# A change to a kernel

A Trainium2 kernel in raw Bass. Each change is traced through the code before it is run; then its result is given, and at the end why.

## The inputs

From the reference program:

~~~python
D_MODEL = 1024
BATCH = 1
SEQ = 256
DEPTH = 1
DEC_BATCH = 8
DEC_SEQ = 4
PAST_LEN = 2048
PAGE_SIZE = 128
D_RNN = D_MODEL
N_GATE_BLOCKS = 8
GATE_BLOCK = D_RNN // N_GATE_BLOCKS
CONV_A_WIDTH = 4
RG_C = 8.0
D_CONF = D_MODEL
CONF_WIDTH = 31
N_EXPERTS = 32
TOP_K = 4
D_EXPERT = D_MODEL
SWIGLU_LIMIT = 7.0
SWIGLU_ALPHA = 1.702
EPS = 1e-6
D_IN = D_RNN + 2 * D_CONF + 2 * D_MODEL
kernel_name = 'hawk_conformer_moe_parallel_step'
_drawn_inputs = setup_inputs
def setup_inputs(seed: int = 0) -> dict:
    key = jax.random.key(seed)
    ks = jax.random.split(key, 40)
    f32 = jnp.float32
    nrm = lambda k, shape, s: jax.random.normal(k, shape, f32) * s
    L = DEPTH
    lam_u = jax.random.uniform(ks[10], (L, D_RNN), f32, minval=0.9, maxval=0.999)
    lam_s = lam_u ** (1.0 / RG_C)
    return {
        'x_prompt': nrm(ks[0], (BATCH, SEQ, D_MODEL), 1.0),
        'x_sample': nrm(ks[1], (DEC_BATCH, DEC_SEQ, D_MODEL), 1.0),
        'state_conv_a': nrm(ks[2], (L, DEC_BATCH, CONV_A_WIDTH - 1, D_RNN), 1.0),
        'state_h': nrm(ks[3], (L, DEC_BATCH, D_RNN), 0.5),
        'state_conf': nrm(ks[4], (L, DEC_BATCH, CONF_WIDTH - 1, D_CONF), 0.5),
        'g_mix': 1.0 + nrm(ks[5], (L, D_MODEL), 0.02),
        'w_in': nrm(ks[6], (L, D_MODEL, D_IN), D_MODEL ** -0.5),
        'w_conv_a': nrm(ks[7], (L, CONV_A_WIDTH, D_RNN), CONV_A_WIDTH ** -0.5),
        'b_conv_a': nrm(ks[8], (L, D_RNN), 0.02),
        'w_rg_a': nrm(ks[9], (L, N_GATE_BLOCKS, GATE_BLOCK, GATE_BLOCK), GATE_BLOCK ** -0.5),
        'b_rg_a': nrm(ks[11], (L, D_RNN), 0.02),
        'w_rg_x': nrm(ks[12], (L, N_GATE_BLOCKS, GATE_BLOCK, GATE_BLOCK), GATE_BLOCK ** -0.5),
        'b_rg_x': nrm(ks[13], (L, D_RNN), 0.02),
        'rg_lambda': jnp.log(lam_s) - jnp.log1p(-lam_s),
        'w_conf_dw': nrm(ks[14], (L, CONF_WIDTH, D_CONF), CONF_WIDTH ** -0.5),
        'b_conf_dw': nrm(ks[15], (L, D_CONF), 0.02),
        'g_conf_ln': 1.0 + nrm(ks[16], (L, D_CONF), 0.02),
        'b_conf_ln': nrm(ks[17], (L, D_CONF), 0.02),
        'w_conf_pw': nrm(ks[18], (L, D_CONF, D_MODEL), D_CONF ** -0.5),
        'b_conf_pw': nrm(ks[19], (L, D_MODEL), 0.02),
        'w_out': nrm(ks[20], (L, D_MODEL, D_MODEL), D_MODEL ** -0.5),
        'g_ffn': 1.0 + nrm(ks[21], (L, D_MODEL), 0.02),
        'w_router': nrm(ks[22], (L, D_MODEL, N_EXPERTS), D_MODEL ** -0.5),
        'b_router': nrm(ks[23], (L, N_EXPERTS), 0.01),
        'w_gate': nrm(ks[24], (L, N_EXPERTS, D_MODEL, D_EXPERT), D_MODEL ** -0.5),
        'b_gate': nrm(ks[25], (L, N_EXPERTS, D_EXPERT), 0.02),
        'w_up': nrm(ks[26], (L, N_EXPERTS, D_MODEL, D_EXPERT), D_MODEL ** -0.5),
        'b_up': nrm(ks[27], (L, N_EXPERTS, D_EXPERT), 0.02),
        'w_down': nrm(ks[28], (L, N_EXPERTS, D_EXPERT, D_MODEL), D_EXPERT ** -0.5),
        'b_down': nrm(ks[29], (L, N_EXPERTS, D_MODEL), 0.02),
        'g_final': 1.0 + nrm(ks[30], (D_MODEL,), 0.02),
    }
def setup_inputs(seed=0):
    import zlib
    import numpy as np
    out = dict(_drawn_inputs(seed))
    spreads = {}
    factors = {'b_rg_a': 12.833,
     'b_conf_ln': 3.131,
     'b_router': 3.109,
     'b_gate': 6.605,
     'b_up': 8.0,
     'b_down': 6.285,
     'g_final': 21.28,
     'b_rg_x': 5.056}
    for name, (base, spread) in spreads.items():
        noise = np.random.default_rng([zlib.crc32(name.encode()), seed]).standard_normal(out[name].shape)
        drawn = base * np.exp(spread * noise) if base else spread * noise
        out[name] = __import__('jax').numpy.asarray(drawn.astype(out[name].dtype))
    for name, factor in factors.items():
        out[name] = (out[name] * factor).astype(out[name].dtype)
    return out
~~~

## The kernel

This version passes the check below. Parts that the changes do not touch are left out, as marked.

~~~python
from contextlib import ExitStack
import numpy as np
import concourse.bass as bass
from concourse import mybir
from concourse.alu_op_type import AluOpType as ALU
ACT = mybir.ActivationFunctionType
F32 = mybir.dt.float32
BF16 = mybir.dt.bfloat16
I32 = mybir.dt.int32
AX_X = mybir.AxisListType.X
P = 128
D = 1024
NT = D // P
T_P = 256
SEQS, STEPS = 8, 4
T_S = SEQS * STEPS
T = T_P + T_S
TILES = 3
T_PAD = TILES * P
KA, KC = 4, 31
HA, HC = KA - 1, KC - 1
# ... lines 22 to 28 left out
SLOTS = 6
KQ = NT // 2
# ... lines 31 to 33 left out
AHEAD = 5
TILE_ORDER = (2, 0, 1)
BK_GU, BK_D, BK_X, BK_SEL, BK_HT, BK_OUT = 0, 2, 3, 4, 5, 6
BANKS = 7
OUT_BANKS = (BK_OUT, BK_GU, BK_SEL)
# ... lines 39 to 47 stand in the diff
    jobs += [(f"ga{c}", "a") for c in range(4)]
    jobs += [(f"ga{c}", "a") for c in range(4, NT)]
    jobs += [("gb0", "a"), ("gb1", "a"), ("mean", "v")]
    jobs += [(f"gb{c}", "a") for c in (2, 3, 4)]
    jobs += [("var", "v")]
    for c in range(NT):
        if c == 3:
            jobs += [("gb5", "a")] + [(f"st{h}", "a") for h in range(2)]
        jobs += [(f"r{c}", "a"), (f"i{c}", "a")]
    jobs += [("gb6", "a"), ("gb7", "a")]
    jobs += [(f"pw{c}", "v") for c in range(NT)]
    jobs += [(f"ho{h}", "a") for h in range(2)]
    jobs += [(n, "v") for n in ("out2", "out00", "ht2a", "ht2b", "out01", "logits2", "ht0a", "ht0b", "out10", "logits0",
                                "ht1a", "out11", "ht1b", "logits1", "rank")]
    return jobs
JOBS = mixer_jobs()
JOB = {name: j for j, (name, _) in enumerate(JOBS)}
def emptied_before(j, who):
    return sum(w == who for _, w in JOBS[:j + 1])
def build(nc, A, O):
    with ExitStack() as ctx:
        def sb(name, shape, dt=F32):
            return ctx.enter_context(nc.sbuf_tensor(name, shape, dt))
        def sem(name):
            return ctx.enter_context(nc.semaphore(name))
        ring = sb("ring", [P, SLOTS, SLOT])
# ... lines 74 to 78 left out
        g_mix = sb("g_mix_c", [P, NT])
        g_ffn = sb("g_ffn_c", [P, NT])
        ident = sb("ident", [P, P])
        ones = sb("ones", [P, P])
# ... lines 83 to 89 left out
        h0 = sb("h0", [P, NT, SEQS])
# ... lines 91 to 107 left out
        TW = NT * T
        XA_W, VX_W = HA + T_P + SEQS * (HA + STEPS), HC + T_P + SEQS * (HC + STEPS)
        hn_w = take(TW)
        xa_w = take(NT * XA_W)
        vx_w = take(NT * VX_W)
        ga_w = take(2 * TW)
        vc_w = take(TW)
        xc_w = take(TW)
        ig_w = take(TW)
        sg_w = take(2 * T)
        def by_tile(w, n=T):
            return w[:, 0:NT * n].rearrange("p (c t) -> p c t", c=NT)
        hn = by_tile(hn_w)
        xa = by_tile(xa_w, XA_W)
        vx = by_tile(vx_w, VX_W)
        gate_a = by_tile(ga_w[:, 0:TW])
        gate_b = by_tile(ga_w[:, TW:2 * TW])
        vc = by_tile(vc_w)
        xc = by_tile(xc_w)
        ig = by_tile(ig_w)
        sg = sg_w.rearrange("p (b t) -> p b t", b=2)
        rt = by_tile(vx_w)
        aa = by_tile(xa_w)
        mt = by_tile(ig_w)
# ... lines 132 to 138 stand in the diff
        raw_bias = [ig_w[:, 0:D], ig_w[:, D:2 * D], ig_w[:, 0:D]]
        R_VS, R_XP = HC, HC + T_S
        R_XS = R_XP + HA
        N_NEW = R_XS + SEQS * HA
        new_cols = ig_w[:, D:D + NT * N_NEW].rearrange("p (c t) -> p c t", c=NT)
        silu = [vx_w[:, TW + c * T:TW + (c + 1) * T] for c in range(NT - 1)] + [sg_w[:, T:2 * T]]
        v_sum = xc_w[:, 2 * T_S * KC:2 * T_S * KC + T]
        v_sq = silu[0:NT - 1] + [sg_w[:, 0:T]]
# ... lines 147 to 158 left out
        hid_t = hid_t_w.rearrange("p (b k q s) -> p b k q s", b=2, k=KQ, q=2)
# ... lines 160 to 182 left out
        ps = ctx.enter_context(nc.psum_tensor("ps", [P, 8, 512], F32))
        def bank(j):
            return ps[:, j % BANKS, :]
        conv_ps = ps[:, BANKS, :].rearrange("p (n t) -> p n t", n=2)
        inv_ps = ps[:, BANKS, 0:T]
        s_x = [sem(f"x{i}_loaded") for i in range(TILES)]
        s_par = sem("params_loaded")
        s_sta = sem("conv_a_and_h_state_loaded")
        s_stc = sem("conf_state_loaded")
        s_va = sem("first_value_columns_loaded")
        s_gain = sem("g_mix_loaded")
        s_rt = sem("router_and_g_ffn_loaded")
        s_bias = [sem(f"{n}_bias_loaded") for n in ("gate", "up", "down")]
        s_part = sem("bias_parts_steps")
        s_btab = sem("bias_tables_ready")
        s_zrow = sem("spare_rows_cleared")
        s_gfin = sem("g_final_row_loaded")
# ... lines 200 to 207 left out
        landed = [sem(f"slot{s}_landed") for s in range(SLOTS)]
        used = sem("chunks_used")
        filled = sem("psum_filled")
        empt_a = sem("psum_emptied_by_scalar")
        empt_v = sem("psum_emptied_by_vector")
        s_zero = sem("zeros_ready")
# ... lines 214 to 216 left out
        ord_a = sem("scalar_order")
        s_sq = sem("squares_summed")
        s_ms = sem("mean_squares_ready")
        s_root = sem("roots_ready")
# ... lines 221 to 226 stand in the diff
        s_xc = sem("conv_a_steps")
        s_new = sem("new_columns_packed")
        s_store = sem("output_rows_stored")
        s_st = sem("new_conv_states_stored")
# ... lines 231 to 292 left out
        w_in = A["w_in"][0].rearrange("(p k) n -> p k n", k=NT)
# ... lines 294 to 316 left out
        BY_HALVES = range(SLOTS, 2 * SLOTS - 1)
        HALVED = [m for m in BY_HALVES if m != SHORT]
        def mix_landed(n):
            return 32 * (n // SLOTS + 1) - (16 if n % SLOTS == 0 else 0)
        def slot_of(m):
            return (MIX_CHUNKS + m) % SLOTS
        def landed_by(m0, e=0):
            n = MIX_CHUNKS + m0
            in_mixer = (MIX_CHUNKS - 1 - n % SLOTS) // SLOTS + 1
            held = 16 if n % SLOTS == 0 else 0
            apart = 16 if type(m0) is int and m0 >= N_CHUNKS and slot_of(m0) in (slot_of(N_CHUNKS - 2), slot_of(N_CHUNKS - 1)) else 0
            halved = 16 * sum(m <= m0 and slot_of(m) == slot_of(m0) for m in HALVED)
            return 32 * in_mixer + 16 * (n // SLOTS + 1 - in_mixer) + 16 * e - held - apart + halved
        LAST_FILL = ["vb1", "vb3", "vb5", "vb7", "xa3", "xa7", "ga3", "ga7", "gb3", "gb7", "pw7", "pw7", "out10", "out11"]
        EA = lambda name: emptied_before(JOB[name], "a")
        EV = lambda name: emptied_before(JOB[name], "v")
        CONV_MID = 2 * (KC // 2) + 4
        N_STORES, N_ST = 16 * 3, 16 * (SEQS + 3)
        N_CONV, N_XC = NT * (KC + 2), 2 * NT * KA
        def longest(eng):
            eng.wait_ge(s_cnt, 1)
            return eng.value_load(counts[0:1, E:E + 1], min_val=0, max_val=T)
        def more_pieces(eng, most, piece, before=None, after=None):
            with eng.If(most > CAP):
                done = eng.alloc_register("pieces_done")
                eng.reg_mov(done, 0)
                with eng.Fori(1, -(-T // CAP)) as r:
                    if before is not None:
                        before(r)
                    with eng.Fori(0, E) as e:
                        count = eng.value_load(counts[0:1, bass.ds(e, 1)], min_val=0, max_val=T)
# ... lines 348 to 352 left out
        with nc.Block() as block:
            @block.sync
            def _(sp):
                for i in range(2):
                    sp.dma_start(acc[:, i, :], A["x_prompt"][0, i * P:(i + 1) * P, :]).then_inc(s_x[i], 16)
                for n in range(MIX_CHUNKS):
                    if n == 2:
                        sp.dma_start(sta_rows[0:SEQS * HA, :], flat(A["state_conv_a"][0])).then_inc(s_sta, 16)
                        sp.dma_start(sta_rows[SEQS * HA:SEQS * KA, :], A["state_h"][0]).then_inc(s_sta, 16)
                        sp.dma_start(stc_rows[0:SEQS * HC // 2],
                                     flat(A["state_conf"][0]).rearrange("(h p) d -> p h d", h=2)).then_inc(s_stc, 16)
                    if n == 4:
                        for m, name in enumerate(("w_rg_a", "w_rg_x")):
                            sp.dma_start(w_rg[:, m], A[name][0].rearrange("n c d -> c n d")).then_inc(s_wrg, 16)
                        sp.dma_start(w_rt[:].rearrange("p (q k) e -> p q k e", q=2),
                                     A["w_router"][0].rearrange("(q p k) e -> p q k e", q=2, k=KQ)).then_inc(s_rt, 16)
                        sp.dma_start(b_rt[:], A["b_router"].to_broadcast([P, E])).then_inc(s_rt, 16)
                        sp.dma_start(g_ffn[:].rearrange("p (q k) -> p q k", q=2),
                                     A["g_ffn"][0].rearrange("(q p k) -> p q k", q=2, k=KQ)).then_inc(s_rt, 16)
                    if n >= SLOTS:
                        sp.wait_ge(filled, JOB[LAST_FILL[n - SLOTS]] + 1)
                    for h in range(2):
# ... lines 375 to 381 stand in the diff
                            sp.dma_start(dst, w_pw[:, k:k + 2, :]).then_inc(landed[n % SLOTS], 16)
                        else:
                            dst = slot_half(n, h).rearrange("p (k n) -> p k n", k=4)
                            cols = slice((n - 12) * 512, (n - 11) * 512)
                            sp.dma_start(dst, w_out[:, 4 * h:4 * h + 4, cols]).then_inc(landed[n % SLOTS], 16)
                def load(e, m, slot, kind, q):
                    src = (w_gate, w_up)[q // 2][e, q % 2] if kind == "gu" else w_down[e, q]
                    if type(m) is int and m in BY_HALVES:
                        sp.wait_ge(s_half, m - SLOTS + 1)
                        sp.dma_start(ring[:, slot, 0:HALF], src[:, 0:HALF]).then_inc(landed[slot], 16)
                        if m == SHORT:
                            return
                        sp.wait_ge(used, m - SLOTS + 1)
                        sp.dma_start(ring[:, slot, HALF:], src[:, HALF:]).then_inc(landed[slot], 16)
                        return
                    if type(m) is int and m < SLOTS:
                        sp.wait_ge(filled, JOB[LAST_FILL[MIX_CHUNKS - SLOTS + m]] + 1)
                    else:
                        sp.wait_ge(used, m - SLOTS + 1)
                    sp.dma_start(ring[:, slot, :], src).then_inc(landed[slot], 16)
# ... lines 402 to 405 left out
                def load_early(k):
                    sp.dma_start(early_down[k], w_down[EARLY, k // KQ, :, k % KQ * D:(k % KQ + 1) * D]).then_inc(s_early, 16)
                sp.wait_ge(empt_a, EA("st1"))
                sp.dma_start(flat(O[4][0]), st_rows[0:HC, :]).then_inc(s_st, 16)
                for s in range(SEQS):
                    sp.dma_start(O[7][0][s, HC - STEPS:, :], st_rows[R_VS + s * STEPS:R_VS + (s + 1) * STEPS, :]).then_inc(s_st, 16)
# ... lines 412 to 455 left out
                w_last = A["w_down"][0][E - 1].rearrange("(q p k) n -> q p k n", q=2, k=KQ)
                for c in range(2):
                    m = d_chunk(E - 1, c)
                    sp.wait_ge(used, m - SLOTS + 1)
                    for q in range(2):
                        here = (s_right, s_last)[q] if c else s_left
                        sp.dma_start(slot_half(MIX_CHUNKS + m, q).rearrange("p (k n) -> p k n", k=KQ),
# ... lines 463 to 467 left out
                for i in range(TILES):
                    sp.wait_ge(s_fin, i + 1)
                    dst = O[0][0, i * P:(i + 1) * P, :] if i < 2 else flat(O[1])
                    sp.dma_start(dst, h_tok[0:min(P, T - i * P), i, :]).then_inc(s_end, 16)
                sp.wait_ge(s_end, 48)
            @block.gpsimd
            def _(pool):
                pool.memset(ident[:], 0.0).then_inc(s_seed, 1)
                pool.memset(tri[:], 1.0).then_inc(s_seed, 1)
                pool.memset(ones[:], 1.0 / D).then_inc(s_const, 1)
                pool.memset(ones_h[:], 1.0).then_inc(s_const, 1)
                pool.wait_ge(s_seed, 1)
                pool.affine_select(out=ident[:], in_=ident[:], compare_op=ALU.not_equal, fill=1.0, base=0,
# ... lines 481 to 483 left out
                                   pattern=[[1, P]], channel_multiplier=-1).then_inc(s_const, 1)
                pool.iota(slot_no[:], [[1, CAP]], base=1, channel_multiplier=0,
                          allow_small_or_imprecise_dtypes=True).then_inc(s_const, 1)
                pool.wait_ge(s_const, 5)
# ... lines 488 to 498 stand in the diff
                        pool.dma_start(raw_bias[m][r * E:(r + 1) * E, :],
                                       A[("b_gate", "b_up", "b_down")[m]][0]).then_inc(s_bias[m], 16)
                def split_bias(m):
                    pool.wait_ge(s_bias[m], 48)
                    for s in range(3):
# ... lines 504 to 508 left out
                        ins.then_inc(s_part, 1)
                        pool.wait_ge(s_part, 4 * m + 2 * s + 1)
                        n -= E
                        pool.tensor_tensor(raw_bias[m][0:n, :], raw_bias[m][0:n, :], bias[0:n, m, :],
                                           ALU.subtract).then_inc(s_part, 1)
# ... lines 514 to 520 stand in the diff
                        pool.tensor_tensor(v, v, sg[:, cc % 2, T_P:].rearrange("p (s t) -> p s t", s=SEQS),
                                           ALU.mult).then_inc(s_v, 1)
                    if c == 0:
                        pool.wait_ge(empt_v, EV("par"))
                        pool.wait_ge(empt_a, EA("stc3"))
# ... lines 526 to 528 left out
                    for cc in (c, c + 1):
                        pool.wait_ge(s_v, 2 * cc + 2)
                        v = vx[:, cc, HC + T_P:].rearrange("p (s t) -> p s t", s=SEQS)
                        w = par[:, cc, W_DW:W_DW + KC].unsqueeze(1).to_broadcast([P, SEQS, KC])
                        for t in range(STEPS):
                            ins = pool.tensor_tensor(taps_s[:, cc % 2, :, t, :], v[:, :, t:t + KC], w, ALU.mult)
# ... lines 535 to 543 left out
                pool.dma_start(O[7][0][:, 0:HC - STEPS, :], A["state_conf"][0][:, STEPS:HC, :]).then_inc(s_store, 16)
                pool.wait_ge(s_v, 2 * NT)
                pool.tensor_copy(new_cols[:, :, 0:HC], vx[:, :, T_P:T_P + HC]).then_inc(s_new, 1)
                pool.tensor_copy(new_cols[:, :, R_VS:R_XP].rearrange("p c (s t) -> p c s t", s=SEQS),
                                 vx[:, :, HC + T_P:].rearrange("p c (s t) -> p c s t", s=SEQS)[:, :, :, HC:]).then_inc(s_new, 1)
                pool.wait_ge(empt_a, EA("xa7"))
                pool.tensor_copy(new_cols[:, :, R_XP:R_XS], xa[:, :, T_P:T_P + HA]).then_inc(s_new, 1)
                pool.tensor_copy(new_cols[:, :, R_XS:].rearrange("p c (s t) -> p c s t", s=SEQS),
                                 xa[:, :, HA + T_P:].rearrange("p c (s t) -> p c s t", s=SEQS)[:, :, :, STEPS:]).then_inc(s_new, 1)
# ... lines 553 to 563 left out
                pool.wait_ge(empt_a, EA("ho1"))
                pool.dma_start(O[3][0], st_h[0:1, :]).then_inc(s_store, 16)
                pool.dma_start(O[6][0], st_h[1:1 + SEQS, :]).then_inc(s_store, 16)
                pool.wait_ge(filled, JOB["ht2b"] + 1)
                pool.wait_ge(s_sq, TILES + 1)
                pool.wait_ge(s_low, 1)
                pool.dma_start(acc[T_S:T_S + 1, 2, :], A["g_final"].rearrange("(a d) -> a d", a=1)).then_inc(s_gfin, 16)
# ... lines 571 to 578 stand in the diff
                    act.wait_ge(filled, JOB[name] + 1)
                    return bank(JOB[name])
                def square(i, dst, sums):
                    act.activation(dst, acc[:, i, :], ACT.Square, accum_out=stat[:, sums + i:sums + i + 1]).then_inc(s_sq, 1)
                def root(i, n, means):
# ... lines 584 to 609 stand in the diff
                        z = empty("sta")[:, 0:NT * 32].rearrange("p (c r) -> p c r", c=NT)
                        act.copy(xa[:, :, HA + T_P:].rearrange("p c (s t) -> p c s t", s=SEQS)[:, :, :, 0:HA],
                                 z[:, :, 0:SEQS * HA].rearrange("p c (s t) -> p c s t", s=SEQS))
                        act.copy(h0[:], z[:, :, SEQS * HA:]).then_inc(empt_a, 1)
                        for i in range(4):
                            z = empty(f"stc{i}")
                            for h in range(2):
                                dst = vx[:, 2 * i + h, HC + T_P:].rearrange("p (s t) -> p s t", s=SEQS)[:, :, 0:HC]
                                ins = act.copy(dst, z[:, h * SEQS * HC:(h + 1) * SEQS * HC].rearrange("p (s t) -> p s t", s=SEQS))
                            ins.then_inc(empt_a, 1)
                for c in range(NT):
                    z = empty(f"xa{c}")
                    act.copy(xa[:, c, HA:HA + T_P], z[:, 0:T_P])
                    act.copy(xa[:, c, HA + T_P:].rearrange("p (s t) -> p s t", s=SEQS)[:, :, HA:],
                             z[:, T_P:T].rearrange("p (s t) -> p s t", s=SEQS)).then_inc(empt_a, 1)
                for c in range(4):
                    act.activation(gate_a[:, c, :], empty(f"ga{c}")[:, 0:T], ACT.Sigmoid).then_inc(empt_a, 1)
                for c in range(4, NT):
                    act.activation(gate_a[:, c, :], empty(f"ga{c}")[:, 0:T], ACT.Sigmoid).then_inc(empt_a, 1)
                def gate_b_tiles(cs):
                    for c in cs:
                        act.activation(gate_b[:, c, :], empty(f"gb{c}")[:, 0:T], ACT.Sigmoid).then_inc(empt_a, 1)
                gate_b_tiles((0, 1))
                act.wait_ge(empt_v, EV("mean"))
# ... lines 634 to 636 left out
                act.wait_ge(empt_v, EV("var"))
                act.activation(sg[:, 1, :], sg[:, 0, :], ACT.Sqrt).then_inc(s_root, 1)
                def silu_gates(cs):
                    for c in cs:
                        act.activation(silu[c], vc[:, c, :], ACT.Sigmoid, scale=par[:, c, G_LN:G_LN + 1],
                                       bias=par[:, c, B_LN:B_LN + 1]).then_inc(s_sil, 1)
                def recurrent_gates(cs):
                    for c in cs:
                        act.activation(rt[:, c, :], empty(f"r{c}")[:, 0:T], ACT.Sigmoid,
                                       bias=par[:, c, B_RA:B_RA + 1]).then_inc(empt_a, 1)
                        act.activation(ig[:, c, :], empty(f"i{c}")[:, 0:T], ACT.Sigmoid,
                                       bias=par[:, c, B_RX:B_RX + 1]).then_inc(empt_a, 1)
# ... lines 649 to 652 left out
                for h in range(2):
                    act.copy(st_rows[0:N_NEW, h * 512:(h + 1) * 512], empty(f"st{h}")[0:N_NEW, :]).then_inc(empt_a, 1)
# ... lines 655 to 662 left out
                act.wait_ge(empt_a, EA(f"i{NT - 1}"))
# ... lines 664 to 674 left out
                for h in range(2):
                    act.copy(st_h[0:1 + SEQS, h * 512:(h + 1) * 512], empty(f"ho{h}")[0:1 + SEQS, :]).then_inc(empt_a, 1)
# ... lines 677 to 686 left out
                for n, i in enumerate((2, 0)):
                    if i == 2:
                        act.wait_ge(s_rep, 1)
                    else:
                        act.wait_ge(empt_v, EV("out01"))
# ... lines 692 to 699 left out
                def raw_high(c):
                    act.copy(h_split[:, 0, 1, half(c)], acc[:, 1, half(c)]).then_inc(s_raw, 1)
                def raw_mid(c):
                    act.wait_ge(s_rawr, c + 1)
                    act.copy(h_split[:, 1, 1, half(c)], h_rest[:, half(c)]).then_inc(s_raw, 1)
                act.wait_ge(empt_v, EV("out10"))
# ... lines 706 to 708 left out
                act.wait_ge(empt_v, EV("out11"))
                raw_high(1)
                square_half(1, 13).then_inc(s_sq, 1)
# ... lines 712 to 719 left out
                act.copy(inv_b[:, 1, :], inv_r).then_inc(s_invb, 1)
# ... lines 721 to 728 left out
                def turned(k, b):
                    act.wait_ge(s_htp, k + 1)
                    act.copy(hid_t[:, b], ps[:, BK_HT, :].rearrange("p (k q s) -> p k q s", k=KQ, q=2)).then_inc(s_hts, 1)
                def sigmoid(k):
# ... lines 733 to 735 left out
                    act.activation(sig_e, g_e, ACT.Sigmoid, scale=ALPHA).then_inc(s_sig, 1)
                def selection(g):
                    act.wait_ge(s_stp, g + 1)
                    act.copy(sel_t, ps[:, BK_SEL, 0:T_PAD]).then_inc(s_sts, 1)
# ... lines 740 to 765 left out
                def gain_half(h):
                    act.wait_ge(s_gps, h + 1)
                    act.activation(g_fin[:, h * 512:(h + 1) * 512], ps[:, BK_X, :], ACT.Copy, scale=float(D)).then_inc(s_gsb, 1)
# ... lines 769 to 775 left out
                def last_output(c, halves, done):
                    act.wait_ge(used, d_chunk(E - 1, c) + 1)
                    for h in halves:
                        ins = act.copy(y_e[CAP:2 * CAP, c * 512 + h * 256:c * 512 + (h + 1) * 256],
                                       ps[h * CAP:(h + 1) * CAP, (BK_X, BK_D)[c], 0:256])
                    ins.then_inc(done, 1)
                act.activation(stat[:, 8 * TILES - 1:], ones[:, 0:1], ACT.Sqrt)
# ... lines 783 to 789 left out
                def last_square(i, c):
# ... lines 791 to 797 left out
                    if c == 1:
                        ins.then_inc(s_sq, 1)
# ... lines 800 to 811 left out
                def norm_again():
                    act.wait_ge(s_sum, 1)
                    for i in range(TILES):
                        square(i, h_tok[:, i, :], 0)
                        root(i, 3 * TILES + i + 1, 3)
                more_pieces(act, most, piece, after=norm_again)
            @block.tensor
            def _(pe):
                def fill(name):
                    j = JOB[name]
                    if j >= BANKS:
                        if emptied_before(j - BANKS, "a"):
                            pe.wait_ge(empt_a, emptied_before(j - BANKS, "a"))
                        if emptied_before(j - BANKS, "v"):
                            pe.wait_ge(empt_v, emptied_before(j - BANKS, "v"))
                    return bank(j)
                def turn(dst, src):
                    k = src.shape[0]
                    return nc.tensor.transpose(dst, src, ident[0:k, 0:k])
                pe.wait_ge(s_const, 6)
# ... lines 832 to 859 stand in the diff
                    pe.wait_ge(s_par, 160)
                    z = fill("par")
                    for c in range(NT):
                        ins = turn(z[:, c * N_PAR:(c + 1) * N_PAR], par_rows[0:N_PAR, c * P:(c + 1) * P])
                    ins.then_inc(filled, 1)
                def turn_states():
# ... lines 866 to 871 left out
                    rows = SEQS * HC // 2
                    for i in range(4):
                        z = fill(f"stc{i}")
                        for c in range(2):
                            for h in range(2):
                                src = stc_rows[0:rows, h, (2 * i + c) * P:(2 * i + c + 1) * P]
                                ins = turn(z[:, (2 * c + h) * rows:(2 * c + h + 1) * rows], src)
                        ins.then_inc(filled, 1)
                for n in range(4):
# ... lines 881 to 891 stand in the diff
                    for c in tiles:
                        n = n0 + c // 4
                        pe.wait_ge(landed[n % SLOTS], mix_landed(n))
                        w_in_job(f"{name}{c}", n, c % 4 // 2, c % 2)
# ... lines 896 to 900 left out
                nc.tensor.matmul(fill("mean")[:, 0:T], ones[:], v_sum, start=True, stop=True).then_inc(filled, 1)
# ... lines 902 to 904 left out
                nc.tensor.matmul(z[:, 0:T], ones[:], v_sq[0], start=True, stop=True).then_inc(filled, 1)
# ... lines 906 to 913 left out
                for c in range(NT):
# ... lines 915 to 918 left out
                    for m, name in enumerate(("r", "i")):
                        z = fill(f"{name}{c}")
                        nc.tensor.matmul(z[:, 0:T], w_rg[:, m, c, :], xc[:, c, :], start=True, stop=True).then_inc(filled, 1)
                w_in_block("gb", 8, (6, 7))
                for n in (10, 11):
                    pe.wait_ge(landed[n % SLOTS], mix_landed(n))
                pe.wait_ge(s_s, NT)
                w4 = [slot_half(10 + k // 4, k % 4 // 2).rearrange("p (k n) -> p k n", k=2)[:, k % 2] for k in range(NT)]
                for c in range(NT):
                    z = fill(f"pw{c}")
                    for k in range(NT):
                        ins = nc.tensor.matmul(z[:, 0:T], w4[k][:, c * P:(c + 1) * P], vc[:, k, :],
# ... lines 931 to 933 left out
                for h in range(2):
                    z = fill(f"ho{h}")
                    for c in range(4):
                        ins = turn(z[0:1 + SEQS, c * P:(c + 1) * P], xc[:, 4 * h + c, T_P - 1::STEPS])
                    ins.then_inc(filled, 1)
                for n in (12, 13):
                    pe.wait_ge(landed[n % SLOTS], mix_landed(n))
# ... lines 941 to 950 left out
                def keep_warm(z, n):
                    for _ in range(n):
                        nc.tensor.matmul(z[:, 0:P], ident[:], ident[:], start=True, stop=True)
# ... lines 954 to 959 left out
                def logits_half(i, h, z):
                    pe.wait_ge(empt_v, EV(f"ht{i}{'ab'[h]}"))
# ... lines 962 to 1069 left out
                def gate_up_chunk(b, q, slot, fill, bk=BK_GU, last=None, halves=False):
                    pe.wait_ge(landed[slot], fill)
# ... lines 1072 to 1115 left out
                def down_chunk(b, q, slot, fill, bk=BK_D):
                    pe.wait_ge(landed[slot], fill)
                    rows = [ring[:, slot, t * D:(t + 1) * D] for t in range(4)]
                    down_rows(b, 4 * q, rows, bk).then_inc(used, 1)
                def down(k, b, slots, fills, gathered=None):
                    for q in range(2):
# ... lines 1122 to 1128 left out
                        elif type(k) is int and (k, q) == (0, 1):
                            pe.wait_ge(s_fdr, 32)
                            pe.wait_ge(landed[slots[q]], fills[q])
# ... lines 1132 to 1162 left out
                pe.wait_ge(empt_v, EV("logits1"))
# ... lines 1164 to 1175 left out
                pe.wait_ge(empt_v, EV("rank"))
# ... lines 1177 to 1296 left out
            def _(dve):
# ... lines 1298 to 1302 left out
                def full(name):
                    dve.wait_ge(filled, JOB[name] + 1)
                    return bank(JOB[name])
                V = nc.vector
                for r in range(T_S, P, T_S):
                    V.memset(acc[r:r + T_S, 2, :], 0.0).then_inc(s_zero, 1)
                V.memset(xa[:, :, 0:HA], 0.0)
                V.memset(vx[:, :, 0:HC], 0.0)
                V.memset(lg[:, :, E:], -3.0e38)
                def mean_square(i, n, sums):
                    m = sums + 3 + i
                    dve.wait_ge(s_sq, n)
                    V.tensor_scalar(stat[:, m:m + 1], stat[:, m - 3:m - 2], 1.0 / D, EPS, ALU.mult, ALU.add).then_inc(s_ms, 1)
                def inverse(i, n, sums):
                    m = sums + 3 + i
                    dve.wait_ge(s_root, n if n <= TILES else n + 1)
                    link(V.reciprocal(stat[:, m + 6:m + 7], stat[:, m + 3:m + 4]))
                    return stat[:, m + 6:m + 7]
                def inverse_root(i, n, sums):
# ... lines 1322 to 1335 stand in the diff
                V.scalar_tensor_tensor(lamw[:, 0, :], lam, -1.0, lam, ALU.mult, ALU.max).then_inc(s_lam, 1)
                dve.wait_ge(s_lexp, 1)
                link(V.tensor_scalar(lamw[:, 2, :], lamw[:, 1, :], 2.0, None, ALU.add))
                link(V.reciprocal(lamw[:, 3, :], lamw[:, 2, :]))
# ... lines 1340 to 1349 left out
                def convolve(c, taps, hist, src, dst, w_row, b_row, done):
                    s4 = src[:, :, hist + T_P:].rearrange("p c (s t) -> p c s t", s=SEQS)
                    d4 = dst[:, :, T_P:].rearrange("p c (s t) -> p c s t", s=SEQS)
                    base = c * (2 * taps)
                    for j in range(taps):
                        for n in range(4):
                            cc = c + n % 2
                            w = par[:, cc, w_row + j:w_row + j + 1]
                            if n < 2:
                                x, y = src[:, cc, j:j + T_P], conv_ps[:, n, :]
                            else:
                                x, y = s4[:, cc, :, j:j + STEPS], d4[:, cc]
                            if j == 0:
                                V.tensor_scalar(y, x, w, par[:, cc, b_row:b_row + 1], ALU.mult, ALU.add).then_inc(done, 1)
                            else:
                                dve.wait_ge(done, base + (4 * (j - 1) + n + 1))
                                out = dst[:, cc, 0:T_P] if n < 2 and j == taps - 1 else y
                                V.scalar_tensor_tensor(out, x, w, y, ALU.mult, ALU.add).then_inc(done, 1)
                with dve.Fori(0, NT // 2) as half:
                    c = half * 2
                    dve.wait_ge(s_v, c * 2 + 4)
                    base = c * (KC + 2)
                    for j in range(KC):
                        past = 0
                        if j == KC // 2:
                            dve.wait_ge(s_tap, c + 2)
                            for n in range(2):
                                V.tensor_reduce(vc[:, c + n, T_P:].rearrange("p (s t) -> p s t", s=SEQS),
                                                taps_s[:, n], AX_X, ALU.add).then_inc(s_conv, 1)
                            for n in range(2):
                                dve.wait_ge(s_conv, base + (CONV_MID - 3 + n))
                                V.tensor_scalar(vc[:, c + n, T_P:], vc[:, c + n, T_P:], par[:, c + n, B_DW:B_DW + 1], None,
# ... lines 1382 to 1385 left out
                        for n in range(2):
                            w = par[:, c + n, W_DW + j:W_DW + j + 1]
                            x, y = vx[:, c + n, j:j + T_P], conv_ps[:, n, :]
                            if j == 0:
                                V.tensor_scalar(y, x, w, par[:, c + n, B_DW:B_DW + 1], ALU.mult, ALU.add).then_inc(s_conv, 1)
                            else:
                                dve.wait_ge(s_conv, base + (2 * (j - 1) + n + 1 + (past if j != KC // 2 else 0)))
                                z = vc[:, c + n, 0:T_P] if j == KC - 1 else y
                                V.scalar_tensor_tensor(z, x, w, y, ALU.mult, ALU.add).then_inc(s_conv, 1)
                    dve.wait_ge(s_conv, base + 2 * (KC + 2))
                dve.wait_ge(empt_a, EA("xa1"))
# ... lines 1397 to 1399 left out
                V.tensor_tensor(vc[:, :, :], vc[:, :, :], mean, ALU.subtract).then_inc(empt_v, 1)
                def convolve_a(c):
                    dve.wait_ge(empt_a, EA(f"xa{c + 1}"))
# ... lines 1403 to 1406 left out
                V.tensor_scalar(sg[:, 0, :], full("var")[:, 0:T], EPS, None, ALU.add).then_inc(empt_v, 1)
# ... lines 1408 to 1410 left out
                inv = sg[:, 0, :].unsqueeze(1).to_broadcast([P, NT, T])
                V.tensor_tensor(vc[:, :, :], vc[:, :, :], inv, ALU.mult).then_inc(s_ln, 1)
# ... lines 1413 to 1418 left out
                for h in range(2):
                    k = slice(4 * h, 4 * h + 4)
                    dve.wait_ge(empt_a, EA(f"i{4 * h + 3}"))
# ... lines 1422 to 1439 left out
                V.tensor_tensor_scan(xc_w, xa_w[:, 0:TW], ig_w, 0.0, ALU.mult, ALU.add).then_inc(s_hs, 1)
                dve.wait_ge(s_hs, 1)
                link(V.tensor_tensor(gate_a[:, :, :], gate_a[:, :, :], xc[:, :, :], ALU.mult))
                for c in range(NT):
                    V.scalar_tensor_tensor(mt[:, c, :], full(f"pw{c}")[:, 0:T], par[:, c, B_PW:B_PW + 1], gate_b[:, c, :],
                                           ALU.add, ALU.mult).then_inc(empt_v, 1)
                    dve.wait_ge(empt_v, EV(f"pw{c}"))
# ... lines 1447 to 1449 left out
                def complete(i, halves=(0, 1)):
                    if i == 2:
# ... lines 1452 to 1455 left out
                        ins.then_inc(empt_v, 1)
                        return
                    for h in halves:
                        a = acc[:, i, h * 512:(h + 1) * 512]
                        V.tensor_tensor(a, full(f"out{i}{h}"), a, ALU.add).then_inc(empt_v, 1)
                def repeat_samples():
                    dve.wait_ge(empt_v, EV("out2"))
# ... lines 1463 to 1468 left out
                def take_turned(i, h):
                    z = full(f"ht{i}{'ab'[h]}")[:, :].rearrange("p (k t) -> p k t", k=4)
                    V.tensor_copy(h_cm[:, i, 4 * h:4 * h + 4, :], z).then_inc(empt_v, 1)
# ... lines 1472 to 1489 left out
                def choose(n, i):
                    dve.wait_ge(s_hn, n + 1)
                    V.scalar_tensor_tensor(lg[:, i, 0:E], full(f"logits{i}")[:, 0:E], stat[:, 21 + i:22 + i], b_rt[:], ALU.mult,
                                           ALU.add).then_inc(empt_v, 1)
                    dve.wait_ge(empt_v, EV(f"logits{i}"))
# ... lines 1495 to 1539 left out
                dve.wait_ge(s_sq, 2 * TILES)
# ... lines 1541 to 1572 left out
                def take_pair(e, half):
                    dve.wait_ge(s_xg, e + (half + 1))
                    z = ps[:, BK_X, :].rearrange("p (k s) -> p k s", k=4)
                    ks = slice(4 * half, 4 * half + 4)
# ... lines 1577 to 1617 left out
                for h in (1, 0):
                    ks = slice(4 * h, 4 * h + 4)
# ... lines 1620 to 1628 left out
                V.tensor_copy(rnk2[:, :, :], rank[:, :, :]).then_inc(empt_v, 1)
                dve.wait_ge(empt_v, EV("rank"))
# ... lines 1631 to 1699 left out
                def last_mean(i):
                    dve.wait_ge(s_sq, 2 * TILES + i + 1)
# ... lines 1702 to 1713 left out
                def next_ranks(r):
                    dve.wait_ge(s_cnt, r)
                    V.tensor_scalar(rnk2[:, :, :], rnk2[:, :, :], -float(CAP), None, ALU.add).then_inc(s_cnt, 1)
# ... lines 1717 to 1761 left out
~~~

## The check

Each version is built for the chip and then run in the instruction-level simulator with its race detector on. The run must end, and the outputs must be finite and agree with the reference within bounds. A version can fail by a data race, a semaphore race, a deadlock, NaN or inf, wrong values, a read of memory that it has not written, or a refusal by the build. The simulator fills memory that was never written with NaN and refuses most reads of bytes that still belong to an earlier tile. The race detector takes semaphore waits and drains, with what follows from them, as order. Queue order serves between TensorE's matmuls and transposes, except in the row-tile case below; on another engine it does not order a compute instruction's write after an earlier compute instruction's read, whatever the distance. It also counts as data races, when nothing orders them, two engines on one PSUM bank and 32-partition quadrant, reads included; two matmuls from different row tiles of one tiling mode into one bank and quadrant; and two Pool instructions in which different Q7 cores both read or both write the same 16 partitions, the cores being counted from each operand's start partition. A wait on an engine's compute instruction covers its earlier compute instructions. Most reads of SBUF or PSUM bytes last written under another tensor's name are refused, padding included.

## Change 1, to the kernel above

~~~diff
--- before.py
+++ after.py
@@ -39,9 +39,10 @@
 def mixer_jobs():
     jobs = [(f"hn{k}", "v") for k in range(NT)]
     for c in range(NT):
-        jobs += [(f"va{c}", "a"), (f"vb{c}", "a")]
-        if c == 0:
+        jobs += [(f"va{c}", "v" if c == 0 else "a")]
+        if c == 1:
             jobs += [("par", "v")]
+        jobs += [(f"vb{c}", "v" if c == 0 else "a")]
         if c == 1:
             jobs += [("sta", "a")] + [(f"stc{i}", "a") for i in range(4)]
     jobs += [(f"xa{c}", "a") for c in range(NT)]
@@ -132,7 +133,8 @@
         taps_s = xc_w[:, 0:2 * T_S * KC].rearrange("p (b s t j) -> p b s t j", b=2, s=SEQS, t=STEPS)
         inv_diag = ga_w[:, 0:TILES * P].rearrange("p (i t) -> p i t", i=TILES)
         inv_all = ga_w[:, TILES * P:TILES * P + T]
-        junk = vc_w[:, 0:D]
+        junk = ga_w[:, TW:TW + D]
+        hraw = by_tile(vc_w)
         par_rows = xc_w[:, 0:D]
         sta_rows = xc_w[:, D:2 * D]
         stc_rows = ig_w[:, 0:2 * D].rearrange("p (h d) -> p h d", h=2)
@@ -221,6 +223,8 @@
         s_xn = sem("x_factors_on_diagonal")
         s_inv = sem("x_factors_spread")
         s_inv_sb = sem("x_factors_in_sbuf")
+        s_scl = sem("normed_tiles_ready")
+        s_sg0 = sem("first_gate_sigmoid_ready")
         s_v = sem("v_ready")
         s_conv = sem("conf_conv_steps")
         s_tap = sem("sample_tap_products_ready")
@@ -375,7 +379,11 @@
                         if n < 10:
                             c = w_in_cols(n, h)
                             dst = slot_half(n, h).rearrange("p (k n) -> p k n", k=NT)
-                            sp.dma_start(dst, w_in[:, :, c:c + 256]).then_inc(s_va if n + h == 0 else landed[n % SLOTS], 16)
+                            if n + h == 0:
+                                for k in (0, KQ):
+                                    sp.dma_start(dst[:, k:k + KQ, :], w_in[:, k:k + KQ, c:c + 256]).then_inc(s_va, 16)
+                                continue
+                            sp.dma_start(dst, w_in[:, :, c:c + 256]).then_inc(landed[n % SLOTS], 16)
                         elif n < 12:
                             k = 4 * (n - 10) + 2 * h
                             dst = slot_half(n, h).rearrange("p (k n) -> p k n", k=2)
@@ -488,11 +496,12 @@
                 pool.tensor_tensor(cntf[:, 0:E], ident[:, 0:E], ident[:, E:2 * E], ALU.add).then_inc(s_seed, 1)
                 pool.wait_ge(s_seed, 3)
                 pool.tensor_tensor(bias_rows[:], cntf[:, 0:E], ident[:, 2 * E:3 * E], ALU.add).then_inc(s_const, 1)
+                pool.wait_ge(s_va, 32)
                 for name, r, n in (("w_conf_dw", W_DW, KC), ("w_conv_a", W_CA, KA), ("b_conv_a", B_CA, 1),
                                    ("b_rg_a", B_RA, 1), ("b_rg_x", B_RX, 1), ("rg_lambda", LAM, 1), ("b_conf_dw", B_DW, 1),
                                    ("g_conf_ln", G_LN, 1), ("b_conf_ln", B_LN, 1), ("b_conf_pw", B_PW, 1)):
                     pool.dma_start(par_rows[r:r + n, :], A[name][0] if n > 1 else A[name]).then_inc(s_par, 16)
-                pool.wait_ge(empt_v, EV("hn7"))
+                pool.wait_ge(s_scl, NT)
                 pool.memset(bias[:, :, :], 0.0)
                 def load_bias(m):
                     for r in range(3):
@@ -514,7 +523,7 @@
                         pool.wait_ge(s_part, 4 * m + 2 * s + 2)
                 for c in range(0, NT, 2):
                     for cc in (c, c + 1):
-                        pool.wait_ge(empt_a, EA(f"vb{cc}"))
+                        pool.wait_ge(*((empt_a, EA(f"vb{cc}")) if cc else (s_sg0, 1)))
                         v = vx[:, cc, HC:HC + T_P]
                         pool.tensor_tensor(v, v, sg[:, cc % 2, 0:T_P], ALU.mult).then_inc(s_v, 1)
                         v = vx[:, cc, HC + T_P:].rearrange("p (s t) -> p s t", s=SEQS)[:, :, HC:]
@@ -571,8 +580,8 @@
                 pool.wait_ge(s_store, N_STORES)
             @block.scalar
             def _(act):
+                act.dma_start(g_mix[:], A["g_mix"][0].rearrange("(p k) -> p k", k=NT)).then_inc(s_gain, 16)
                 act.dma_start(acc[0:T_S, 2, :], flat(A["x_sample"])).then_inc(s_x[2], 16)
-                act.dma_start(g_mix[:], A["g_mix"][0].rearrange("(p k) -> p k", k=NT)).then_inc(s_gain, 16)
                 act.wait_ge(s_const, 1)
                 act.activation(stat[:, 8 * TILES - 1:], ones[:, 0:1], ACT.Sqrt)
                 def empty(name):
@@ -584,26 +593,34 @@
                     act.wait_ge(s_ms, n)
                     act.activation(stat[:, means + 3 + i:means + 4 + i], stat[:, means + i:means + i + 1],
                                    ACT.Sqrt).then_inc(s_root, 1)
-                for i in range(TILES):
-                    act.wait_ge(s_x[i], 16)
-                    if i == 2:
-                        act.wait_ge(s_zero, 3)
-                    if i:
-                        act.wait_ge(s_sq, i)
-                    square(i, junk, 0)
-                    root(i, i + 1, 3)
+                act.wait_ge(s_x[2], 16)
+                act.wait_ge(s_zero, 3)
+                square(2, junk, 0)
+                act.wait_ge(s_x[0], 16)
+                act.wait_ge(s_sq, 1)
+                square(0, junk, 0)
+                root(2, 1, 3)
+                root(0, 2, 3)
+                act.wait_ge(s_x[1], 16)
+                act.wait_ge(s_sq, 2)
+                square(1, junk, 0)
+                root(1, 3, 3)
                 act.wait_ge(s_inv, 1)
                 act.copy(inv_all, inv_ps).then_inc(s_inv_sb, 1)
                 for c in range(NT):
-                    z = empty(f"va{c}")
-                    act.copy(vx[:, c, HC:HC + T_P], z[:, 0:T_P])
-                    act.copy(vx[:, c, HC + T_P:].rearrange("p (s t) -> p s t", s=SEQS)[:, :, HC:],
-                             z[:, T_P:T].rearrange("p (s t) -> p s t", s=SEQS)).then_inc(empt_a, 1)
-                    z = empty(f"vb{c}")
-                    if c >= 2:
-                        act.wait_ge(s_v, 2 * c - 2)
-                    act.activation(sg[:, c % 2, :], z[:, 0:T], ACT.Sigmoid).then_inc(empt_a, 1)
-                    if c == 0:
+                    if c:
+                        z = empty(f"va{c}")
+                        act.copy(vx[:, c, HC:HC + T_P], z[:, 0:T_P])
+                        act.copy(vx[:, c, HC + T_P:].rearrange("p (s t) -> p s t", s=SEQS)[:, :, HC:],
+                                 z[:, T_P:T].rearrange("p (s t) -> p s t", s=SEQS)).then_inc(empt_a, 1)
+                        z = empty(f"vb{c}")
+                        if c >= 2:
+                            act.wait_ge(s_v, 2 * c - 2)
+                        act.activation(sg[:, c % 2, :], z[:, 0:T], ACT.Sigmoid).then_inc(empt_a, 1)
+                    else:
+                        act.wait_ge(empt_v, EV("vb0"))
+                        act.activation(sg[:, 0, :], sg[:, 0, :], ACT.Sigmoid).then_inc(s_sg0, 1)
+                    if c == 1:
                         act.wait_ge(s_lam, 1)
                         act.activation(lamw[:, 1, :], lamw[:, 0, :], ACT.Exp, scale=-1.0).then_inc(s_lexp, 1)
                     if c == 1:
@@ -832,28 +849,36 @@
                 def turn_x(k, i):
                     n = min(P, T - i * P)
                     ins = turn(bank(JOB[f"hn{k}"])[:, i * P:i * P + n], acc[0:n, i, k::NT])
-                    if i == TILES - 1:
+                    if i == 1:
                         ins.then_inc(filled, 1)
-                for i in range(TILES):
+                for i in TILE_ORDER:
                     pe.wait_ge(s_x[i], 16)
                     for k in range(BANKS):
                         turn_x(k, i)
-                pe.wait_ge(s_xn, TILES)
-                for i in range(TILES):
-                    n = min(P, T - i * P)
-                    ins = nc.tensor.matmul(inv_ps[:, i * P:i * P + n], ones[0:n, :], inv_diag[0:n, i, 0:n], start=True, stop=True)
-                ins.then_inc(s_inv, 1)
                 for k in range(BANKS, NT):
                     fill(f"hn{k}")
+                    for i in TILE_ORDER:
+                        turn_x(k, i)
+                def spread_factors():
+                    pe.wait_ge(s_xn, TILES)
                     for i in range(TILES):
-                        turn_x(k, i)
+                        n = min(P, T - i * P)
+                        ins = nc.tensor.matmul(inv_ps[:, i * P:i * P + n], ones[0:n, :], inv_diag[0:n, i, 0:n], start=True,
+                                               stop=True)
+                    ins.then_inc(s_inv, 1)
                 def w_in_job(name, n, h, i):
                     w = slot_half(n, h).rearrange("p (k n) -> p k n", k=NT)
                     z = fill(name)
+                    x = hraw if name in ("va0", "vb0") else hn
                     for k in range(NT):
                         if name == "va0":
                             pe.wait_ge(empt_v, EV(f"hn{k}"))
-                        ins = nc.tensor.matmul(z[:, 0:T], w[:, k, i * P:(i + 1) * P], hn[:, k, :],
+                            if k == KQ:
+                                spread_factors()
+                                pe.wait_ge(s_va, 32)
+                        if name == "va1":
+                            pe.wait_ge(s_scl, k + 1)
+                        ins = nc.tensor.matmul(z[:, 0:T], w[:, k, i * P:(i + 1) * P], x[:, k, :],
                                                start=(k == 0), stop=(k == NT - 1))
                     ins.then_inc(filled, 1)
                 def turn_params():
@@ -881,11 +906,11 @@
                     pe.wait_ge(*((landed[n % SLOTS], mix_landed(n)) if n else (s_va, 16)))
                     for i in range(2):
                         w_in_job(f"va{2 * n + i}", n, 0, i)
+                        if (n, i) == (0, 1):
+                            turn_params()
                         if n + i == 0:
                             pe.wait_ge(landed[0], mix_landed(0))
                         w_in_job(f"vb{2 * n + i}", n, 1, i)
-                        if n + i == 0:
-                            turn_params()
                     if n == 0:
                         turn_states()
                 def w_in_block(name, n0, tiles=range(NT)):
@@ -1322,14 +1347,35 @@
                     mean_square(i, n, sums)
                     return inverse(i, n, sums)
                 dve.wait_ge(s_const, 6)
-                for i in range(TILES):
-                    inv = inverse_root(i, i + 1, 0)
-                    V.tensor_scalar(inv_diag[:, i, :], ident[:], inv, float(D), ALU.mult, ALU.mult).then_inc(s_xn, 1)
+                def take_raw(ks):
+                    for k in ks:
+                        V.tensor_scalar(hraw[:, k, :], full(f"hn{k}")[:, 0:T], g_mix[:, k:k + 1], None,
+                                        ALU.mult).then_inc(empt_v, 1)
+                def factor(i, n):
+                    V.tensor_scalar(inv_diag[:, i, :], ident[:], inverse(i, n, 0), float(D), ALU.mult,
+                                    ALU.mult).then_inc(s_xn, 1)
+                mean_square(2, 1, 0)
+                mean_square(0, 2, 0)
+                factor(2, 1)
                 dve.wait_ge(s_gain, 16)
+                take_raw((0,))
+                factor(0, 2)
+                take_raw((1,))
+                mean_square(1, 3, 0)
+                take_raw((2,))
+                factor(1, 3)
+                take_raw((3, 4, 5, 6, 7))
                 dve.wait_ge(s_inv_sb, 1)
-                for k in range(NT):
-                    V.scalar_tensor_tensor(hn[:, k, :], full(f"hn{k}")[:, 0:T], g_mix[:, k:k + 1], inv_all, ALU.mult,
-                                           ALU.mult).then_inc(empt_v, 1)
+                for k in range(2):
+                    V.tensor_tensor(hn[:, k, :], hraw[:, k, :], inv_all, ALU.mult).then_inc(s_scl, 1)
+                z = full("va0")
+                V.tensor_tensor(vx[:, 0, HC:HC + T_P], z[:, 0:T_P], inv_all[:, 0:T_P], ALU.mult)
+                V.tensor_tensor(vx[:, 0, HC + T_P:].rearrange("p (s t) -> p s t", s=SEQS)[:, :, HC:],
+                                z[:, T_P:T].rearrange("p (s t) -> p s t", s=SEQS),
+                                inv_all[:, T_P:T].rearrange("p (s t) -> p s t", s=SEQS), ALU.mult).then_inc(empt_v, 1)
+                for k in range(2, NT):
+                    V.tensor_tensor(hn[:, k, :], hraw[:, k, :], inv_all, ALU.mult).then_inc(s_scl, 1)
+                V.tensor_tensor(sg[:, 0, :], full("vb0")[:, 0:T], inv_all, ALU.mult).then_inc(empt_v, 1)
                 V.tensor_copy(par[:].rearrange("p c n -> p (c n)"), full("par")[:, 0:NT * N_PAR]).then_inc(empt_v, 1)
                 dve.wait_ge(empt_v, EV("par"))
                 lam = par[:, :, LAM]
~~~

### Trace

1. Hunks in order.
- `mixer_jobs`: va0 and vb0 become "v"; par moves between va1 and vb1. Touches JOB indices, banks and the EA/EV counts.
- `junk` moves to `ga_w[:, TW:TW + D]`; new `hraw` on `vc_w`.
- New semaphores `s_scl`, `s_sg0`.
- sync: the first w_in half becomes two DMAs (k 0:4 and 4:8), each adding 16 to `s_va`.
- gpsimd: wait `s_va` 32 before the parameter DMAs; wait `s_scl` 8 before the bias memset; wait `s_sg0` for cc=0.
- scalar: g_mix DMA first; squares in order 2, 0, 1; va0/vb0 evacuation leaves ACT; in-place sigmoid on `sg[:, 0]`; Exp moves to c=1.
- tensor: turns in order 2, 0, 1; `spread_factors` inside va0 at k=4, with `s_va` 32 there; va1 waits on `s_scl`; va0/vb0 read `hraw`; `turn_params` comes after va1.
- vector: raw tiles, factors, `hn` scaling, va0/vb0 evacuation.

2. Job numbers. hn0..7 = 0..7, va0 = 8, vb0 = 9, va1 = 10, par = 11, vb1 = 12, sta = 13, stc0..3 = 14..17, va2 = 18. Banks are j%7: hn7 0, va0 1, vb0 2, va1 3, par 4, vb1 5, sta 6. The PE program gives va0, vb0, va1, `turn_params`, vb1, `turn_states`, the same order, so `filled` matches. Fills: va0 waits `empt_v` 2 (hn1), vb0 3, va1 4, stc1 waits 9 (va0), stc2 waits 10 (vb0), stc3 waits `empt_v` 10 and `empt_a` 1 (va1). DVE increments in order hn0..7, va0, vb0, par: 8, 9, 10, 11. ACT starts its count at va1. The counts agree.

3. Does the statistics chain deadlock? ACT: square(2) gives `s_sq` 1; square(0) gives 2; root(2) needs `s_ms` 1; root(0) needs 2; square(1) gives `s_sq` 3; root(1) needs `s_ms` 3. DVE: mean_square(2) on `s_sq` 1, mean_square(0) on 2, factor(2) on `s_root` 1, raw0, factor(0) on 2, raw1, mean_square(1) on `s_sq` 3, raw2, factor(1) on `s_root` 3, raw3..7. Each wait is met by an earlier item of the other engine. The stat columns differ per tile. Successive `junk` writes are separated by `act.wait_ge(s_sq, 1)` and 2. square(2) reads all 128 rows, which `s_x[2]` 16 and `s_zero` 3 cover together.

4. Turns. `filled` rises at i==1, the last entry of (2, 0, 1), so each hn bank is complete. hn7 goes to bank 0 after `empt_v` 1. DVE reads hn0 only after `filled` 1, and PE then writes other banks until that wait. No bank is shared at one time.

5. `spread_factors` at k=4 of va0. It follows `empt_v` 5, and `pe.wait_ge(s_xn, TILES)` is met because factor(1) precedes raw3. It writes bank 7 while va0 accumulates in bank 1; by the Trainium skill's PSUM page, a first matmul clears only its own bank's bits, so the va0 sum is kept. ACT copies `inv_ps` to `inv_all`, columns 384..671 of `ga_w`; `junk` is 2304..3327. No overlap.

6. DVE `hn` scaling. Does k=0,1 read `hraw` with only queue order behind it? `dve.wait_ge(s_inv_sb, 1)` follows PE's wait on `empt_v` 5, which covers raw0..4. For k=2..7, `full("va0")` follows PE's wait on `empt_v` 8. Both read-after-writes are covered. va1 waits `s_scl` k+1 = 1..8, which DVE reaches after va0; va0 does not need `s_scl`. No cycle.

7. Values of va0/vb0. The column factor commutes with the contraction, so raw product times `inv_all` equals the former result. `sg[:, 0]` holds scaled vb0; ACT waits `empt_v` 10 and applies the sigmoid in place; Pool waits `s_sg0` 1, which transitively covers the `vx` writes. ACT's next use of `sg[:, 0]` at c=2 waits `s_v` 2, both cc=0 products. Each new DVE op has at most one PSUM input.

8. Reuse of space. gate_a overwrites `inv_all` on ACT after `act.wait_ge(empt_v, EV("vb0"))`, and DVE's last `inv_all` read is vb0. Convolution output on `vc_w` starts after `s_v`, hence after `filled` vb0, so PE's reads of `hraw` are done. The place of `bias` is in left-out lines, but `s_scl` 8 implies hn7 emptied, so that wait is stronger than before. Exp at c=1 waits `s_lam`, which needs par, filled before vb1: no cycle.

9. `s_va`. Writers, issued back to back with no wait between: DMA of k 0:4 (+16) and DMA of k 4:8 (+16). Readers: at n=0, `pe.wait_ge(*((landed[n % SLOTS], mix_landed(n)) if n else (s_va, 16)))`, then 32 at k=4, and Pool's 32. The two waits for 32 need everything, so they are sound. Is 16 tied to the first DMA? The DMA page says a DMA's semaphore climbs as up to 16 engines finish independently, that completion is not FIFO per issuing engine, and that two in-flight DMAs sharing one semaphore let a wait pass before the first has fully landed. Ten engines' increments of the first and six of the second also make 16.

10. Does anything else order the first DMA before matmul k=0..3? PE's other waits there are `s_const` 6, `empt_v` 1..4, from x and g_mix, and `s_x`; none concerns `ring` slot 0. The next wait on the weights is 32 at k=4, after matmuls 0..3 have read `w[:, 0..3]`. The wait for 16 can be met by different increments, and the read of `ring` would then also be unordered with the first DMA. Before the change one DMA alone raised `s_va`. Elsewhere the printed code waits for full totals (`s_par` 160, `s_bias` 48) or separates parts (`s_right`, `s_last`).

11. Weighing. Order, counts, banks, aliasing and arithmetic of the rearrangement hold in the printed lines. The one fault is the wait for `s_va` 16 with two 16-increment DMAs in flight, present on every schedule as an ambiguous wait; stale weights follow only on some. The forecast is a semaphore race at that wait, with a reported data race on slot 0 as the second possibility. A pass would need the detector to treat two DMAs of one queue as completing in order.

Verdict before the run: it fails with a semaphore race (chance of passing: 14 in 100).

### Result

The version failed with a semaphore race.

~~~text
SemaphoreRace: PE (I-1152) waits for semaphore $106 first_value_columns_loaded >= 16, which can be met by SP (I-54) (incremented it to 16) and also by SP (I-55) (incremented it to 32): on hardware the wait may pass after either.
~~~

## Trying a fix

Steps 9 and 10 found this. In the message, I-1152 is the wait for `s_va` 16 at n=0; I-54 and I-55 are the copies of k 0:4 and 4:8, raising $106 to 16 and 32. The second copy needs its own semaphore.

~~~diff
--- before.py
+++ after.py
@@ -193,4 +193,5 @@
         s_stc = sem("conf_state_loaded")
         s_va = sem("first_value_columns_loaded")
+        s_va_rest = sem("first_value_columns_rest_loaded")
         s_gain = sem("g_mix_loaded")
         s_rt = sem("router_and_g_ffn_loaded")
@@ -382,5 +383,6 @@
                             if n + h == 0:
                                 for k in (0, KQ):
-                                    sp.dma_start(dst[:, k:k + KQ, :], w_in[:, k:k + KQ, c:c + 256]).then_inc(s_va, 16)
+                                    sp.dma_start(dst[:, k:k + KQ, :],
+                                                 w_in[:, k:k + KQ, c:c + 256]).then_inc(s_va_rest if k else s_va, 16)
                                 continue
                             sp.dma_start(dst, w_in[:, :, c:c + 256]).then_inc(landed[n % SLOTS], 16)
@@ -497,5 +499,6 @@
                 pool.wait_ge(s_seed, 3)
                 pool.tensor_tensor(bias_rows[:], cntf[:, 0:E], ident[:, 2 * E:3 * E], ALU.add).then_inc(s_const, 1)
-                pool.wait_ge(s_va, 32)
+                pool.wait_ge(s_va, 16)
+                pool.wait_ge(s_va_rest, 16)
                 for name, r, n in (("w_conf_dw", W_DW, KC), ("w_conv_a", W_CA, KA), ("b_conv_a", B_CA, 1),
                                    ("b_rg_a", B_RA, 1), ("b_rg_x", B_RX, 1), ("rg_lambda", LAM, 1), ("b_conf_dw", B_DW, 1),
@@ -876,5 +879,5 @@
                             if k == KQ:
                                 spread_factors()
-                                pe.wait_ge(s_va, 32)
+                                pe.wait_ge(s_va_rest, 16)
                         if name == "va1":
                             pe.wait_ge(s_scl, k + 1)
~~~

Each semaphore now has one copy and a full total of 16. Matmuls k=0..3 of va0 follow the first copy, and k=4..7 and every later job follow both. Pool still waits for both copies. No wait for 32 on `s_va` remains that could block. The patch adds one semaphore, which should fit. The remaining risk is a second fault that the build or detector hid, perhaps in the left-out lines around the moved `bias` wait. Chance of passing: 86 in 100.

The patched version passed the check.

The simulator no longer reports the ambiguous count, and it reports no data race on slot 0, whose read hung on that wait; the patched version was not run on a chip. The patch cures the fault: PE still starts va0 after the first piece. Pool waits for both pieces, as it did under the change, so nothing is given up. The price is one more semaphore. The printed lines show no other place to mend.

## Why change 1 failed

The deciding rule stands in the message and in the Trainium skill's DMA page: completion is not FIFO per issuing engine, each DMA's engines finish independently, and two DMAs in flight on one semaphore can pass a partial count. Before the change a single DMA raised `s_va`, so its 16 was a full total. By that page a chip could multiply weights that had not landed (not run).

The trace in hindsight. Step 9 decided it, by asking whether 16 is tied to the first DMA; step 10 confirmed that PE has no other wait that covers the k 0:4 weights. One clause of step 6 is loose: DVE raises `s_scl` to 1 and 2 before `full("va0")`, and only counts 3 to 8 come after va0. Its conclusion of no cycle stands, because va0 does not wait on `s_scl`. The job numbers 8 to 18, the `empt_v` counts 9 and 10, and the columns 384..671 against 2304..3327 hold when recounted. The possible data race on slot 0 in step 11 is the same fault. The pass of the patched version also closes, for the simulator, the doubts over squares order, `hraw` and the moved jobs, and over the place of `bias`, which step 8 left to lines not printed.

To carry over. When one DMA is split in two so that a consumer can start on the first part, check that a wait for the first part's count cannot be met by the second part's increments. A shared semaphore supports only the full total while both are in flight.
